# A change to a kernel

A Trainium2 kernel in raw Bass. Each change is traced through the code before it is run; then its result is given, and at the end why.

## The inputs

From the reference program:

~~~python
D_MODEL = 1024
BATCH = 1
SEQ = 512
DEPTH = 2
DEC_BATCH = 1
DEC_SEQ = 256
PAST_LEN = 128
GRID_W = 64
HEAD_DIM = 64
D_MIX = D_MODEL
A_HEADS = 4
A_DIM = A_HEADS * HEAD_DIM
A_LORA_W = 32
A_LORA_A = 32
A_LORA_G = 64
B_HEADS = 8
B_DIM = B_HEADS * HEAD_DIM
NA_KH_MAX = 8
NA_KW = 16
C_DIM = D_MIX - A_DIM - B_DIM
C_GROUPS = C_DIM // HEAD_DIM
HY_ORDER = 2
HY_BANDS = 16
HY_EMB = 1 + 2 * HY_BANDS
HY_FF = 64
HY_FAST_DECAY_PCT = 0.3
HY_SLOW_DECAY_PCT = 1.5
HY_TARGET = 1e-2
D_FF = 2816
NORM_EPS = 1e-5
GN_EPS = 64e-5
A_COLS = 3 * A_DIM + 2 * A_LORA_W + 2 * A_LORA_A + A_LORA_G
B_COLS = 3 * B_DIM
C_COLS = (HY_ORDER + 1) * C_DIM
N_PROJ = A_COLS + B_COLS + C_COLS
kernel_name = 'hybrid_bidir_rwkv7_natten2d_hyena_encoder'
~~~

The reference program's inputs, by name, type and shape:

~~~text
x_prompt: float32 [1, 512, 1024]
x_sample: float32 [1, 256, 1024]
norm_ffn1: float32 [2, 1024]
ffn1_w_in: float32 [2, 1024, 5632]
ffn1_w_out: float32 [2, 2816, 1024]
norm_mix: float32 [2, 1024]
w_in: float32 [2, 1024, 3264]
rwkv_mu: float32 [2, 960]
rwkv_w0: float32 [2, 2, 256]
rwkv_w_up: float32 [2, 2, 32, 256]
rwkv_a0: float32 [2, 2, 256]
rwkv_a_up: float32 [2, 2, 32, 256]
rwkv_g_up: float32 [2, 64, 256]
rwkv_k_k: float32 [2, 256]
rwkv_k_a: float32 [2, 256]
rwkv_r_k: float32 [2, 4, 64]
rwkv_ln_g: float32 [2, 256]
rwkv_ln_b: float32 [2, 256]
na_rpb: float32 [2, 8, 15, 31]
na_out_norm: float32 [2, 512]
hy_conv_w: float32 [2, 3, 768]
hy_conv_b: float32 [2, 768]
hy_ff_w1: float32 [2, 33, 64]
hy_ff_b1: float32 [2, 64]
hy_ff_w2: float32 [2, 64, 64]
hy_ff_b2: float32 [2, 64]
hy_ff_w3: float32 [2, 64, 1024]
hy_sin_freq: float32 [2, 64]
hy_bias: float32 [2, 2, 256]
hy_out_norm: float32 [2, 256]
w_out: float32 [2, 1024, 1024]
norm_ffn2: float32 [2, 1024]
ffn2_w_in: float32 [2, 1024, 5632]
ffn2_w_out: float32 [2, 2816, 1024]
final_norm: float32 [1024]
~~~

## The kernel

This version passes the check below. Parts that the changes do not touch are left out, as marked.

~~~python
from contextlib import ExitStack
import numpy as np
import concourse.bass as bass
from concourse import mybir
F32 = mybir.dt.float32
F32R = mybir.dt.float32r
BF16 = mybir.dt.bfloat16
ACT = mybir.ActivationFunctionType
ALU = mybir.AluOpType
AX = mybir.AxisListType
P = 128
LAYERS = 2
D = 1024
KT = D // P
SEQ, DEC = 512, 256
T = SEQ + DEC
SEGS = [(0, SEQ), (SEQ, DEC)]
HALF = T // 2
FF = 2816
FT = FF // P
HD = 64
GRID = 64
A_DIM, B_DIM, C_DIM = 256, 512, 256
A_TILES, C_TILES, QK_TILES, V_TILES = 8, 6, 8, 4
PROJ_TILES = A_TILES + C_TILES + QK_TILES + V_TILES
OUT_TILES = D // P
# ... lines 27 to 30 left out
RAWS, SPLITS = 3, 4
USES = FF_USES + PROJ_TILES + OUT_TILES + FF_USES
CH = 64
CHUNKS = T // CH
HB = CHUNKS // 2
# ... lines 36 to 41 left out
NEG = -1e30
PAIRS, QUADS = 4, 12
KEYS = 256
# ... lines 45 to 50 stand in the diff
         ("na_out_norm", 4), ("hy_conv_w", 18), ("hy_conv_b", 6), ("hy_out_norm", 2),
         ("hy_ff_b1", 1), ("hy_ff_b2", 1), ("hy_sin_freq", 1), ("final_norm", 8)]
POFF = {}
# ... lines 54 to 70 left out
HCOLS = [("forward", 2560), ("inverse", 2560), ("decay", 1536), ("z", 768)]
# ... lines 72 to 76 left out
TAP_TILES = [(0, 1, 2, 3), (4, 5)]
# ... lines 78 to 86 left out
    t0 = 256 * (g % 2) + g // 2 if g < 4 else SEQ + g - 4
    return slice(t0, t0 + 255, 2)
HOFF = {}
NHY = 0
for _name, _n in HCOLS:
    HOFF[_name] = NHY
# ... lines 93 to 95 left out
        self.sem, self.count, self.sent = sem, {k: i + 1 for i, k in enumerate(keys)}, 0
        assert len(self.count) == len(keys)
    def at(self, *key):
        return self.sem, self.count[key]
    def inc(self, *key):
        self.sent += 1
        assert self.count[key] == self.sent, (key, self.count[key], self.sent)
        return self.sem, 1
def build(nc, xT, wa, par_d, small_d, const_d, hy_d, hw_d, bias_d, outT):
    v_rows = nc.dram_tensor("v_rows", (LAYERS, T, B_DIM), F32).ap()
    cqk = nc.dram_tensor("conv_q_k", (LAYERS, C_TILES + QK_TILES, P, T), F32).ap()
    kern_d = nc.dram_tensor("kern_rows", (LAYERS, 3, P, 4, 512), F32).ap()
    with ExitStack() as ctx:
        def sem(name):
            return ctx.enter_context(nc.semaphore(name))
        ctx.enter_context(nc.sbuf_tensor("fence", [P, 212000], mybir.dt.uint8))
        class Region:
            def __init__(self, at, end):
                self.at, self.end = (at + 31) // 32 * 32, end
            def __call__(self, name, shape, dtype=F32):
                t = nc.alloc_sbuf_tensor_at(name, shape, dtype, offset=self.at)
                self.at += (4 * int(np.prod(shape[1:])) + 31) // 32 * 32
                assert self.at <= self.end, (name, self.at, self.end)
                return t
        LIMIT = 229368
        TILE = 4 * T
# ... lines 122 to 127 left out
        eps = fix("eps", [P, 3])
# ... lines 129 to 132 left out
        Z = fix.at
        Z_SPLIT = Z + 2 * KT * TILE
        Z_MIXED = Z_SPLIT + 2 * SPLITS * 4 * KT * P
        Z_AFTER = Z_MIXED + OUT_TILES * TILE
# ... lines 137 to 139 left out
        wh, wl = [wsp(n, [P, SPLITS, KT, P], F32R) for n in ["wh", "wl"]]
# ... lines 141 to 169 left out
        mixed = nc.alloc_sbuf_tensor_at("mixed", [P, OUT_TILES, T], F32, offset=Z_MIXED)
        rw = Region(Z_MIXED + 2 * TILE, LIMIT)
        kk = rw("kk", [P, 2, T])
# ... lines 173 to 175 left out
        pa = rw("pa", [P, A_TILES, T])
# ... lines 177 to 187 left out
        tmp = Region(tmp_at, LIMIT)("tmp", [P, 4, T])
# ... lines 189 to 195 left out
        NR = rb("NR", [P, CHUNKS, 3, CH])
        Q = rb("Q", [P, CHUNKS, 2, CH])
        M2X = rb("M2X", [P, CHUNKS, 2, CH])
        sq_a = rb("sq_a", [P, CHUNKS, CH])
        DEAD = rb.at
        second = per_d(1)
# ... lines 202 to 232 stand in the diff
        ps = ctx.enter_context(nc.psum_tensor("ps", [P, 8, 512], F32))
        s_const, s_par = sem("const_loaded"), sem("par_loaded")
        s_x = [sem(f"x_half_loaded{i}") for i in range(2)]
        s_hz, s_hy = sem("filter_inputs_loaded"), sem("hyena_tables_loaded")
        s_dec, s_tab = sem("decay_loaded"), [sem(f"fold_table_loaded{i}") for i in range(2)]
        s_kst, s_kl = sem("kernel_stored"), sem("kernel_loaded")
        s_wa = [sem(f"w_tile_loaded{i}") for i in range(RAWS)]
        s_whi, s_w = sem("w_high_ready"), sem("w_split_ready")
        s_sq, s_acc, s_sum, s_root = sem("norm_squares"), sem("norm_squares_added"), sem("norm_sums"), sem("norm_root")
        s_hhi, s_h, s_rtp, s_rt = sem("h_high_ready"), sem("h_split_ready"), sem("root_turned"), sem("root_by_token")
        s_gu, s_gate, s_up, s_silu, s_mul, s_ahi, s_act = (sem(n) for n in (
            "gate_up_ready", "gate_scaled", "up_scaled", "silu_done", "gated", "act_high_ready", "act_split_ready"))
        s_mhi, s_m, s_fin = sem("mixed_high_ready"), sem("mixed_split_ready"), sem("final_ready")
        s_fo, s_xup = sem("out_product_ready"), sem("x_updated")
        s_pj, s_raw, s_mixd = sem("proj_ready"), sem("raw_copied"), sem("raw_mixed")
        s_qk, s_qkc, s_vc = sem("qkv_ready"), sem("qk_scaled"), sem("v_scaled")
        s_vstep, s_astep = sem("vector_step"), sem("scalar_step")
# ... lines 250 to 256 stand in the diff
        s_zero, s_eps, s_out = sem("pads_zeroed"), sem("eps_set"), sem("stored")
        s_spill, s_back, s_clear = sem("x_spilled"), sem("x_back"), sem("eye_placed")
        L = range(LAYERS)
        DI = [(d, i) for d in range(2) for i in range(2)]
        BATCH = 11
        CHAIN_AT = {0: 2, 1: 3, 2: 4, 3: 5, 4: 6, 6: 7}
        TAIL_AT = {(2, 8): ("read", 0, 0), (2, 9): ("read", 0, 1), (3, 0): ("mean", 0, 0), (3, 1): ("mean", 0, 1),
# ... lines 264 to 267 left out
        def k_rp():
# ... lines 269 to 272 left out
            for q in range(4):
                for s in range(BATCH):
                    for f in range(2):
                        out += [("b", q, s, f)]
                        if s == 5 and q < 3:
                            out += [("lora", q + 1, f)]
                        if f == 0 and q == 2 and s in CHAIN_AT:
# ... lines 280 to 287 stand in the diff
            exps = lambda q: [(n, q) for n in ("expE", "expL", "expN")]
            out += [("sig", 0)] + exps(0)
            for q in range(4):
                for s in range(BATCH):
                    for f in range(2):
                        if s in ACT_STAGES:
                            out += [("b", q, s, f)]
                        if f == 0 and q == 3 and s in (0, 1):
                            out += [("osq", 0, s)]
                        if f == 0 and q == 3 and s in (2, 3):
                            out += [("oroot", 0, s - 2)]
                    if s == 5 and q < 3:
                        out += [("sig", q + 1)]
                    if s == 7 and q < 3:
# ... lines 302 to 308 stand in the diff
                out += [("ksq", i), ("kmax", i), ("vt", i), ("kk", i)]
            out += [("cum", 0), ("keys", 0), ("feat_ab", 0), ("feat", 0)]
            for q in range(4):
                for s in range(BATCH):
# ... lines 313 to 325 left out
                        out += [("rk", s - 2)]
                    if q == 3 and s in (4, 5):
                        out += [("onorm", 0, s - 4)]
# ... lines 329 to 336 stand in the diff
                job = FILTER_AT[u]
                if job[0] == "taps":
                    out += [("taps", job[1], job[3] + i) for i in range(2)]
# ... lines 340 to 376 left out
        rp, ra_, rv = (Events(sem(n), layer_keys(k)) for n, k in
# ... lines 378 to 384 left out
        def cs(name, p0=0, p1=P):
            return cst[p0:p1, COFF[name]:COFF[name] + dict(CCOLS)[name]]
# ... lines 387 to 391 left out
        def bank(b, n=512):
            return ps[:, b, 0:n]
        def units(b):
            return ps[:, b, 0:HALF].rearrange("p (c t) -> p c t", t=CH)
# ... lines 396 to 406 left out
        def half_cols(t, i, f):
            return t[:, i, f * HB:(f + 1) * HB, :]
        def forward(trig, a, g):
# ... lines 410 to 414 left out
        def columns(ap, rows):
            return ap.rearrange("p (c r) -> p c r", r=rows)
        def quad_columns(ap, g):
            if g < 4:
                return grid(ap[:, 0:SEQ], 8)[:, 16 * g:16 * g + 32, :]
            return grid(ap[:, SEQ:T], 4)
        def v_of(l, hd, g, kt):
            slot = (use_base(l, 1) + A_TILES + C_TILES + QK_TILES + hd // 2) % SPLITS
            v0 = P * slot + HD * (hd % 2)
            return vwin[:, V_OF[g][kt], v0:v0 + HD] if g < 4 else vdec[:, kt, v0:v0 + HD]
        def chain(d, s):
# ... lines 426 to 434 left out
        def use_base(l, part):
            return USES * l + [0, FF_USES, FF_USES + PROJ_TILES, FF_USES + PROJ_TILES + OUT_TILES][part]
# ... lines 437 to 470 left out
        def _(sp):
# ... lines 472 to 485 left out
            for l in L:
                for u in range(0 if l else 1, FF_USES + 3):
                    load_tile(USES * l + u)
                sp.wait_ge(s_xup, x_count(l, 0) + FF_OUTS)
                sp.dma_start(outT, x[:, :, :]).then_inc(s_spill, 16)
                for u in range(FF_USES + 3, FF_USES + A_TILES + 5):
                    load_tile(USES * l + u)
                for n in range(C_TILES + QK_TILES):
                    if n < C_TILES:
                        sp.wait_ge(s_mixd, 14 * l + A_TILES + n + 1)
                    else:
                        sp.wait_ge(s_qkc, 8 * l + n - C_TILES + 1)
                    sp.dma_start(cqk[l, n], stage[n % STAGES][:, :]).then_inc(s_st[n % STAGES], 16)
# ... lines 499 to 501 left out
                for tt in range(6):
                    sp.wait_ge(s_vc, 6 * l + tt + 1)
                    sp.dma_start(v_rows[l, P * tt:P * tt + P, :], vst[:, tt % 2, :]).then_inc(s_vst[tt % 2], 16)
                for i in range(STAGES):
                    n = C_TILES + QK_TILES - STAGES + i
                    sp.wait_ge(*stored(l, n))
                for i in range(2):
                    sp.wait_ge(s_vst[i], 48 * (l + 1))
                def load_bias(k):
                    n = QUADS * l + k
                    if k >= BIASES:
# ... lines 513 to 542 stand in the diff
                for u in range(FF_USES + PROJ_TILES + RAWS, USES):
                    if l + 1 < LAYERS and u == USES - FF_USES // 2:
                        sp.wait_ge(s_h, 8 * 3 * (l + 1))
                        load_params(l + 1)
                    load_tile(USES * l + u)
            sp.wait_ge(s_fin, 1)
            sp.dma_start(outT, hout[:, :, :]).then_inc(s_out, 16)
            sp.wait_ge(s_out, 16)
        @block.gpsimd
        def _(pool):
            def load_decay(s):
                g = TAP_TILES[s]
                pool.dma_start(dec[:, 0:len(g), :].rearrange("p g c -> p (g c)"),
                               hy_d[:, HOFF["decay"] + 256 * g[0]:HOFF["decay"] + 256 * g[0] + 256 * len(g)]).then_inc(s_dec, 16)
# ... lines 557 to 581 left out
            for l in L:
# ... lines 583 to 585 left out
                pool.dma_start(hz[0:33, :], hy_d[0:33, HOFF["z"]:HOFF["z"] + T]).then_inc(s_hz, 16)
# ... lines 587 to 603 left out
                for o in range(2):
                    for j, a in enumerate(FOLD_ORDER):
                        pool.wait_ge(*hv.at(l, "dft", o, a))
                        ya, yb = yab[:, j % 2, 0, :], yab[:, j % 2, 1, :]
                        pool.tensor_tensor(sums[:, a, 0, :], ya, yb, ALU.add)
# ... lines 609 to 614 stand in the diff
                return pe.matmul(out, lhsT, rhs, start=start, stop=stop)
            def mm3(out, lhs, rhs, start, stop):
                mm(out, lhs[0], rhs[0], start, False)
                mm(out, lhs[0], rhs[1], False, False)
                return mm(out, lhs[1], rhs[0], False, stop)
            def norm():
                pe.wait_ge(s_acc, 7 * (norms[0] + 1))
                for f in range(2):
                    mm(bank(6 + f, HALF), cs("ones"), rstd[:, f * HALF:(f + 1) * HALF]).then_inc(s_sum, 1)
                norms[0] += 1
            def tile_in(n):
                pe.wait_ge(s_w, n + 1)
                return wh[:, n % SPLITS, :, :], wl[:, n % SPLITS, :, :]
            def w_k(w, c):
                return w[0][:, c, :], w[1][:, c, :]
            def h_k(c, cols):
                return hh[:, c, cols], hl[:, c, cols]
# ... lines 632 to 765 left out
            def batch(l, q, s, f):
                i, c0, o, F = q % 2, f * HB, 4 * f, feat[q % 2]
# ... lines 768 to 810 left out
                m.then_inc(*rp.inc(l, "b", q, s, f))
            def lora(l, q, f):
# ... lines 813 to 818 left out
                mm(bank(ab, tn), small[arow, lo:lo + P], pa[arow, 6, t0:t0 + tn]).then_inc(*rp.inc(l, "lora", q, f))
            def chain_step(l, d, s, b):
                pe.wait_ge(*rv.at(l, "state", d, s - 1))
                for i in range(2):
                    for c, col in chain(d, s - 1):
                        for hd in range(2):
                            r = slice(64 * hd, 64 * hd + 64)
                            m = mm(ps[r, b, (2 * i + col) * CH:(2 * i + col + 1) * CH], trans[d][r, i, c, :],
                                   state[r, i, c, :])
# ... lines 828 to 839 stand in the diff
                    m = mm(units(banks[f]), cs("blk"), half_cols(olocal[d], i, f))
                m.then_inc(*rp.inc(l, "mean", d, i))
            def var(l, d, i, *banks):
                pe.wait_ge(*ra_.at(l, "osq", d, i))
                for f in range(2):
                    m = mm(bank(banks[f], HALF), cs("blk"), tmp[:, 2 * i, f * HALF:(f + 1) * HALF])
                m.then_inc(*rp.inc(l, "var", d, i))
            def between(l, q, s):
                if q == 2 and s in CHAIN_AT:
                    chain_step(l, 0, CHAIN_AT[s], 1 if s == 6 else 3)
                if q == 2 and s == 8:
                    pe.wait_ge(*rv.at(l, "state", 0, 7))
                    pe.wait_ge(*rv.at(l, "b", 2, 7, 1))
                    read(l, 0, 0, 3, 7)
                if q == 2 and s == 9:
                    pe.wait_ge(*rv.at(l, "oread", 0, 0))
                    read(l, 0, 1, 3, 7)
                if q == 3 and s in (0, 1):
                    if s == 0:
                        pe.wait_ge(*rv.at(l, "b", 2, 10, 1))
                        pe.wait_ge(*ra_.at(l, "b", 2, 10, 1))
                    else:
                        pe.wait_ge(*rv.at(l, "ocen", 0, 0))
                    mean(l, 0, s, 3, 7)
                if q == 3 and s in (2, 3):
                    pe.wait_ge(*rv.at(l, "ocen", 0, 1))
# ... lines 866 to 899 left out
            def conv_proj(l):
# ... lines 901 to 903 left out
                for i in range(C_TILES):
# ... lines 905 to 907 left out
                    if i == 4:
                        pe.wait_ge(*rv.at(l, "vt", 1))
                        pe.wait_ge(*ra_.at(l, "tanh"))
# ... lines 911 to 913 left out
            def rwkv(l):
                pe.wait_ge(s_clear, l + 1)
                for q in range(4):
                    pe.wait_ge(*rv.at(l, "feat", q))
                    for s in range(BATCH):
                        if (q, s) == (2, 7):
                            pe.wait_ge(*rv.at(l, "state", 0, 7))
                        if (q, s) == (2, 10):
                            pe.wait_ge(*rv.at(l, "oread", 0, 1))
                        if (q, s) == (3, 7):
                            pe.wait_ge(*ra_.at(l, "gate", 0))
                        if (q, s) == (3, 10):
                            pe.wait_ge(*ra_.at(l, "gate", 1))
                        for f in range(2):
                            batch(l, q, s, f)
                            if (q, s, f) == (2, 5, 0):
                                pe.wait_ge(*rv.at(l, "state", 0, 6))
                            if s == 5 and q < 3:
                                lora(l, q + 1, f)
                            if f == 0:
                                between(l, q, s)
# ... lines 935 to 949 stand in the diff
                    pe.wait_ge(s_g3, gns[0] - 1)
                for f in range(2):
                    m = mm(bank(2 * (gns[0] % 2) + f, HALF), cs("blk"), sqb[:, gns[0] % 2, f * HALF:(f + 1) * HALF])
                m.then_inc(s_g2, 1)
                gns[0] += 1
            def hyena(l):
# ... lines 956 to 963 left out
                for o in range(2):
                    if o == 0:
                        pe.wait_ge(*hv.at(l, "tr", 4))
                        pe.wait_ge(*ha.at(l, "tr", 5))
                        pe.wait_ge(s_hy, 32 * (l + 1))
# ... lines 969 to 1016 left out
            def attention(l):
                def scores(k):
                    hp_, g0 = QUAD_OF[k]
                    n = QUADS * l + k
                    if n >= 2:
                        pe.wait_ge(s_sm, n - 1)
# ... lines 1023 to 1028 left out
                def turn(k):
                    n = QUADS * l + k
                    pe.wait_ge(s_pn, n + 1)
                    for a in range(2):
                        if n:
                            pe.wait_ge(s_tc[a], n)
                        for j in range(4):
                            m = pe.transpose(ps[:, 4 + a, P * j:P * j + P],
                                             sc[:, n % SCB, 2 * a + j // 2, P * (j % 2):P * (j % 2) + P], cs("ident"))
                        m.then_inc(s_tr, 1)
                def weigh(k):
                    hp_, g0 = QUAD_OF[k]
# ... lines 1041 to 1064 stand in the diff
                    if i >= 2:
                        pe.wait_ge(s_qkc, 8 * l + i - 1)
                    for s, (t0, tn) in enumerate(SEGS):
                        for c in range(KT):
                            m = mm3(bank(2 * (i % 2) + s, tn), w_k(w, c), h_k(c, slice(t0, t0 + tn)), c == 0, c == KT - 1)
# ... lines 1070 to 1084 stand in the diff
                    w = tile_in(use_base(l, 2) + m_)
                    for f in range(2):
                        v = 2 * m_ + f
                        if v >= 4:
                            pe.wait_ge(s_xup, x_count(l, 2) + v - 3)
                        cols = slice(f * HALF, (f + 1) * HALF)
# ... lines 1091 to 1096 left out
            for l in L:
                pe.wait_ge(s_par, 32 * (l + 1))
                ffn(l, 0)
                for i in range(A_TILES):
                    proj(l, i)
# ... lines 1102 to 1109 stand in the diff
                mix_out(l)
                ffn(l, 1)
            norm()
        @block.scalar
        def _(sa):
            A = sa.activation
# ... lines 1116 to 1130 left out
            def split_to(n):
                while split[0] <= min(n, LAYERS * USES - 1):
                    t = split[0]
                    sa.wait_ge(s_wa[t % RAWS], 16 * (t // RAWS + 1))
                    if t >= SPLITS:
                        sa.wait_ge(*tile_used(t - SPLITS))
# ... lines 1137 to 1139 left out
            def square(m, ready):
                if ready:
                    sa.wait_ge(s_xup, ready)
                if m >= 2:
                    sa.wait_ge(s_acc, 7 * norms[0] + max(m - 2, 1))
                A(sqb[:, m % 2, :], x[:, m, :], ACT.Square).then_inc(s_sq, 1)
# ... lines 1146 to 1245 left out
            def osq(l, d, i):
                sa.wait_ge(*rv.at(l, "ocen", d, i))
                A(tmp[:, 2 * i, :], olocal[d][:, i, :, :].rearrange("p c t -> p (c t)"), ACT.Square)\
                    .then_inc(*ra_.inc(l, "osq", d, i))
            def oroot(l, d, i, *banks):
                sa.wait_ge(*rp.at(l, "var", d, i))
                parts = [(slice(f * HALF, (f + 1) * HALF), bank(banks[f], HALF)) for f in range(2)]
                inverse_root(tmp[:, 2 * i + 1, :], parts, eps[:, 1:2], 1.0).then_inc(*ra_.inc(l, "oroot", d, i))
            def kroot(l, i):
# ... lines 1255 to 1257 left out
                inverse_root(tmp[:, 2, :], [(slice(0, T), tmp[:, 2, :])], eps[:, 2:3], float(HD))\
                    .then_inc(*ra_.inc(l, "kroot", i))
            def conv_proj(l, cap):
                for i in range(C_TILES):
                    split_to(min(use_base(l, 1) + A_TILES + i + 2, cap))
                    if i == 0:
                        sa.wait_ge(s_mixd, 14 * l + A_TILES)
                        A(pa[0:64, 7, :], pa[0:64, 7, :], ACT.Sigmoid)
                        A(pa[0:64, 6, :], pa[0:64, 6, :], ACT.Tanh).then_inc(*ra_.inc(l, "tanh"))
                        sa.wait_ge(s_rtp, l + 1)
                        sa.copy(rtok[:, :], ps[:, 7, 0:6]).then_inc(s_rt, 1)
                    if i in (1, 3):
                        kroot(l, i // 2)
            def rwkv(l):
                for q in range(4):
                    for s in range(BATCH):
                        for f in range(2):
# ... lines 1275 to 1278 left out
                            if f == 0 and q == 3 and s in (2, 3):
                                oroot(l, 0, s - 2, 3, 7)
                        if s == 5 and q < 3:
                            sigmoids(l, q + 1)
                        if s == 7 and q < 3:
                            exps(l, q + 1)
                        if q == 3 and s in (6, 8):
# ... lines 1286 to 1297 stand in the diff
                    sa.wait_ge(s_g4, n - 1)
                A(sqb[:, n % 2, :], mixed[:, tile, :], ACT.Square).then_inc(s_g1, 1)
                gns[0] += 1
            def gn_root(n):
                sa.wait_ge(s_g2, n + 1)
                inverse_root(sqb[:, n % 2, :], halves(2 * (n % 2)), eps[:, 0:1], 1.0).then_inc(s_g3, 1)
            def hyena(l):
                for g in range(6):
                    if g >= 2:
                        gn(g)
                    if g % 2:
                        sa.wait_ge(*hp.at(l, "tr", g))
                        sa.copy(vx[:, g, :, :].rearrange("p a c -> p (a c)"), bank(5)).then_inc(*ha.inc(l, "tr", g))
# ... lines 1311 to 1313 left out
                for o in range(2):
                    for j, a in enumerate(FOLD_ORDER):
# ... lines 1316 to 1318 left out
                        sa.copy(odd[:, j % 2, :], bank(2 * (j % 2) + 1)).then_inc(*ha.inc(l, "odd", o, a))
            def qkv(l, cap):
# ... lines 1321 to 1329 left out
                for tt in range(6):
                    sa.wait_ge(s_qk, 14 * l + 8 + tt + 1)
                    if tt > 1:
                        sa.wait_ge(s_vst[tt % 2], 48 * l + 16 * (tt // 2))
                    A(vst[:, tt % 2, :], bank(tt % 2), ACT.Copy, scale=rtok[:, tt:tt + 1]).then_inc(s_vc, 1)
            def attention(l):
                def exps(k):
                    n = QUADS * l + k
                    b = n % SCB
                    sa.wait_ge(s_sm, n + 1)
# ... lines 1340 to 1342 left out
                def turned(k):
                    n = QUADS * l + k
                    sa.wait_ge(s_tr, 2 * n + 2)
                    sa.copy(pT[:, n % 2, 1, :], bank(5)).then_inc(s_tc[1], 1)
                def weighed(k):
                    hp_, g0 = QUAD_OF[k]
# ... lines 1349 to 1356 stand in the diff
                        turned(k - 2)
                    if k >= 3:
                        weighed(k - 3)
            def high_mixed(l, tiles):
                for k in tiles:
                    sa.copy(mh[:, k, :], mixed[:, k, :]).then_inc(s_mhi, 1)
# ... lines 1363 to 1384 left out
            for l in L:
                cap_b = use_base(l, 2) - 1
                norm()
                ffn(l, 0, cap_b)
                norm()
                for i in range(A_TILES):
                    split_to(min(use_base(l, 1) + i + 2, cap_b))
# ... lines 1392 to 1398 stand in the diff
                hyena(l)
                use_log_exp()
                for i in range(2):
# ... lines 1402 to 1409 left out
        def _(ve):
# ... lines 1411 to 1414 left out
            M, AD, SU = ALU.mult, ALU.add, ALU.subtract
# ... lines 1416 to 1462 left out
            def filters(l, unit):
# ... lines 1464 to 1480 left out
                if job and job[0] == "taps":
                    _, o, s, p0 = job
                    ve.wait_ge(s_dec, 16 * (2 * l + 1 + s))
                    g0 = TAP_TILES[s][0]
# ... lines 1485 to 1565 left out
            def scale_qk(l, i):
# ... lines 1567 to 1569 left out
                scale = HD ** -0.5 if i < 4 else 1.0
# ... lines 1571 to 1680 left out
            def features(l, q, second):
                d, i = divmod(q, 2)
                F = feat[q % 2]
# ... lines 1684 to 1721 left out
            def state_step(l, d, s, b):
                ve.wait_ge(*rp.at(l, "chain", d, s))
                for c, col in chain(d, s):
                    pcol = [p for p, q in chain(d, s - 1) if q == col][0]
                    got = ps[:, b, 0:256].rearrange("p (i q t) -> p i q t", i=2, q=2)[:, :, col, :]
                    de = pc[d][:, :, pcol].unsqueeze(2).broadcast_to([P, 2, CH])
                    step(TT(state[:, :, c, :], got, de, M))
                    m = TT(state[:, :, c, :], state[:, :, c, :], inject[d][:, :, pcol, :], AD)
                m.then_inc(*rv.inc(l, "state", d, s))
            def oread(l, d, i, *banks):
                ve.wait_ge(*rp.at(l, "read", d, i))
                ve.wait_ge(*ra_.at(l, "b", 2 * d + i, BATCH - 1, 1))
                for f in range(2):
                    m = TT(half_cols(olocal[d], i, f), half_cols(olocal[d], i, f), units(banks[f]), AD)
                m.then_inc(*rv.inc(l, "oread", d, i))
            def ocen(l, d, i, *banks):
                ve.wait_ge(*rp.at(l, "mean", d, i))
                ve.wait_ge(*rv.at(l, "oread", d, i))
                for f in range(2):
                    m = TT(half_cols(olocal[d], i, f), half_cols(olocal[d], i, f), units(banks[f]), SU)
                m.then_inc(*rv.inc(l, "ocen", d, i))
            def onorm(l, d, i):
                ve.wait_ge(*ra_.at(l, "oroot", d, i))
                o = flat(olocal[d][:, i, :, :])
                step(TT(o, o, tmp[:, 2 * i + 1, :], M))
                if d == 0:
                    m = TS(mixed[:, i, :], o, prm("rwkv_ln_g", i), prm("rwkv_ln_b", i), M, AD)
                else:
                    step(TS(o, o, prm("rwkv_ln_g", i), prm("rwkv_ln_b", i), M, AD))
                    m = TT(mixed[:, i, :], mixed[:, i, :], o, AD)
                m.then_inc(*rv.inc(l, "onorm", d, i))
# ... lines 1753 to 1758 left out
            def rwkv(l):
                for n in range(C_TILES + QK_TILES - STAGES, C_TILES + QK_TILES):
                    ve.wait_ge(*stored(l, n))
                for q in range(4):
                    for s in range(BATCH):
# ... lines 1764 to 1782 left out
                        if q == 3 and s in (4, 5):
# ... lines 1784 to 1786 left out
                            onorm(l, 0, s - 4)
                            ve.wait_ge(*rv.at(l, "onorm", 0, s - 4))
                            TT(mixed[:, s - 4, :], mixed[:, s - 4, :], ksum[:, s - 4, :], AD)
# ... lines 1790 to 1807 stand in the diff
                gns[0] += 1
            def hyena(l):
                for g in range(6):
# ... lines 1811 to 1817 left out
                for o in range(2):
                    kcol = slice(256 * o, 256 * o + 256)
                    for j, a in enumerate(FOLD_ORDER):
# ... lines 1821 to 1823 left out
                        TT(xab[:, 1, :], bank(b), odd[:, j % 2, :], SU).then_inc(*hv.inc(l, "take", o, a))
# ... lines 1825 to 1854 left out
            def attention(l):
                def smooth(k):
                    hp_, g0 = QUAD_OF[k]
                    n = QUADS * l + k
                    b = n % SCB
                    ve.wait_ge(s_bias[n % BIASES], 16 * (n // BIASES + 1))
                    ve.wait_ge(s_sc, n + 1)
                    if n >= SCB:
                        ve.wait_ge(s_tr, 2 * (n - SCB + 1))
# ... lines 1864 to 1868 left out
                    TS(nmax[:, b, :], rmax[:, b, :], -1.0, None, M).then_inc(s_sm, 1)
# ... lines 1870 to 1877 left out
                def turned(k):
                    n = QUADS * l + k
                    ve.wait_ge(s_tr, 2 * n + 1)
                    if n >= 2:
                        ve.wait_ge(s_pv, n - 1)
                    ve.tensor_copy(pT[:, n % 2, 0, :], bank(4)).then_inc(s_tc[0], 1)
# ... lines 1884 to 1893 stand in the diff
                        split_to(use_base(l, 2))
                    ve.wait_ge(s_mhi, 8 * l + k + 1)
                    TT(ml[:, k, :], mixed[:, k, :], mh[:, k, :].bitcast(F32), SU).then_inc(s_m, 1)
                for m in range(OUT_TILES):
                    split_to(use_base(l, 2) + m + 2)
# ... lines 1899 to 1905 left out
            ve.memset(eps[:, 1:2], GN_EPS).then_inc(s_eps, 1)
# ... lines 1907 to 1916 left out
            for l in L:
# ... lines 1918 to 1936 left out
                for i in range(QK_TILES):
# ... lines 1938 to 1942 left out
                        keys(l, 0)
                    if i in (3, 4):
# ... lines 1945 to 1951 stand in the diff
                ve.wait_ge(s_back, 16 * (l + 1))
                mix_out(l)
# ... lines 1954 to 1956 left out
            for c in range(KT):
# ... lines 1958 to 1991 left out
    for s, (t0, tn) in enumerate(SEGS):
# ... lines 1993 to 2003 left out
def bias_layout(rpb):
    out = np.full((LAYERS, QUADS, P, 2, 2, KEYS), NEG, np.float32)
    for n, (pair, g0) in enumerate(QUAD_OF):
        for e in range(2):
            rows = 8 if g0 < 4 else 4
# ... lines 2009 to 2017 left out
            got = rpb[:, 2 * pair:2 * pair + 2, kr - qr + 7, np.clip(kc - qc + 15, 0, 30)]
# ... lines 2019 to 2059 left out
    out.update(wa=np.stack(wa), par=np.stack(par), small=np.stack(small),
               const=constants(), hyc=hyena_constants(), hyw=np.stack(hw), bias=bias_layout(a["na_rpb"]))
# ... lines 2062 to 2073 left out
~~~

## The check

Each version is built for the chip and then run in the instruction-level simulator with its race detector on. The run must end, and the outputs must be finite and agree with the reference within bounds. A version can fail by a data race, a semaphore race, a deadlock, NaN or inf, wrong values, a read of memory that it has not written, or a refusal by the build. The simulator fills memory that was never written with NaN and refuses most reads of bytes that still belong to an earlier tile. The race detector takes semaphore waits and drains, with what follows from them, as order. Queue order serves between TensorE's matmuls and transposes, except in the row-tile case below; on another engine it does not order a compute instruction's write after an earlier compute instruction's read, whatever the distance. It also counts as data races, when nothing orders them, two engines on one PSUM bank and 32-partition quadrant, reads included; two matmuls from different row tiles of one tiling mode into one bank and quadrant; and two Pool instructions in which different Q7 cores both read or both write the same 16 partitions, the cores being counted from each operand's start partition. A wait on an engine's compute instruction covers its earlier compute instructions. Most reads of SBUF or PSUM bytes last written under another tensor's name are refused, padding included.

## Change 1, to the kernel above

~~~diff
--- before.py
+++ after.py
@@ -45,6 +45,8 @@
 KEY_BASE = [0, 64, 192, 256, 512, 512]
 V_OF = [(0, 1), (4, 5), (5, 6), (2, 3)]
 V_COLUMN = [0, 16, 32, 48, 8, 24, 40]
+TAIL_ITEMS = [("chain", s) for s in range(2, 8)] + [(n, i, f) for n in ("read", "mean", "var") for i in range(2) for f in range(2)]
+TAIL_DONE = len(TAIL_ITEMS) // 2
 QUAD_OF = [(hp, 4) for hp in range(PAIRS)] + [(hp, g) for hp in range(PAIRS) for g in (0, 2)]
 PCOLS = [("norm_ffn1", 8), ("norm_mix", 8), ("norm_ffn2", 8), ("rwkv_mu", 8), ("rwkv_w0", 4), ("rwkv_a0", 4),
          ("rwkv_k_k", 2), ("rwkv_k_a", 2), ("rwkv_r_k", 2), ("rwkv_ln_g", 2), ("rwkv_ln_b", 2),
@@ -202,31 +204,31 @@
         state = rb("state", [P, 2, CHUNKS, CH])
         trans, inject, query, olocal = zip(first, second)
         ALPHA, RHO, EYE, BETA = range(4)
-        aft = Region(Z_AFTER, LIMIT)
+        aft = Region(Z_AFTER + 2 * TILE, LIMIT)
         conv = aft("conv", [P, C_TILES, T])
         q_at = aft.at
-        qT = aft("qT", [P, 4, T])
-        kT = aft("kT", [P, 4, T])
-        vdec = aft("vdec", [P, 2, 512])
+        SCB, BIASES = 3, 3
+        sc = aft("sc", [P, SCB, 4, KEYS])
+        pT = aft("pT", [P, 2, 2, 512])
+        rmax, nmax, ssum, rsum = [aft(n, [P, SCB, 4]) for n in ["rmax", "nmax", "ssum", "rsum"]]
         assert aft.at <= tmp_at
-        na = Region(Z, Z_MIXED)
-        SCB, BIASES = 3, 4
+        xq = Region(16544, 16544 + KT * TILE)
+        qT = xq("qT", [P, 4, T])
+        vdec = xq("vdec", [P, 2, 512])
+        na = Region(Z, DEAD)
+        kT = na("kT", [P, 4, T])
         bias = na("bias", [P, BIASES, 4, KEYS])
         vwin = na("vwin", [P, 7, 512])
-        assert na.at <= DEAD
-        sc = na("sc", [P, SCB, 4, KEYS])
-        pT = na("pT", [P, 2, 2, 512])
-        rmax, nmax, ssum, rsum = [na(n, [P, SCB, 4]) for n in ["rmax", "nmax", "ssum", "rsum"]]
-        hy = Region(na.at, Z_MIXED)
+        hy = Region(DEAD, Z_MIXED)
         ftab = hy("ftab", [P, 2, 10, P])
         gtab = hy("gtab", [P, 2, 1280])
-        hy1 = Region(Z, na.at)
+        hy1 = Region(Z, DEAD)
         sums = hy1("sums", [P, 3, 2, 512])
         odd = hy1("odd", [P, 2, 512])
         kern = nc.alloc_sbuf_tensor_at("kern", [P, 3, 2, 2, 512], F32, offset=16544)
         hy3 = Region(q_at, LIMIT)
         vx = hy3("vx", [P, 6, 2, 256])
-        zt = hy3("zt", [P, 6, 256])
+        zt = nc.alloc_sbuf_tensor_at("zt", [P, 6, 256], F32, offset=Z_AFTER)
         xab = hy3("xab", [P, 2, 512])
         uv = hy3("uv", [P, 2, 2, 512])
         yab = hy3("yab", [P, 2, 2, 512])
@@ -250,7 +252,7 @@
         s_bias = [sem(f"bias_loaded{i}") for i in range(BIASES)]
         s_vst, s_vw = [sem(f"v_rows_stored{i}") for i in range(2)], sem("v_windows_loaded")
         s_st = [sem(f"tile_stored{i}") for i in range(STAGES)]
-        s_ql, s_cl = sem("q_k_v_loaded"), sem("conv_loaded")
+        s_ql, s_vd, s_cl = sem("q_k_loaded"), sem("v_decode_loaded"), sem("conv_loaded")
         s_sc, s_sm, s_pr, s_pn = sem("scores_ready"), sem("scores_biased"), sem("exp_done"), sem("probs_normed")
         s_tr, s_tc, s_pv, s_pvc = sem("probs_turned"), [sem(f"turned_copied{a}") for a in range(2)], sem("attn_out"), sem("attn_out_copied")
         s_g1, s_g2, s_g3, s_g4 = sem("gnorm_squares"), sem("gnorm_sums"), sem("gnorm_root"), sem("gnorm_done")
@@ -280,8 +282,7 @@
                             out += [("chain", 0, CHAIN_AT[s])]
                         if f == 0 and (q, s) in TAIL_AT:
                             out += [TAIL_AT[q, s]]
-            out += [("chain", 1, s) for s in range(2, 8)]
-            return out + [(n, 1, i) for n in ("read", "mean", "var") for i in range(2)]
+            return out + [("chain", 1, t[1]) if t[0] == "chain" else (t[0], 1) + t[1:] for t in TAIL_ITEMS]
         ACT_STAGES = (2, 3, 4, 5, 7, 8, 10)
         def k_ra():
             out = [("tanh",)] + [("kroot", i) for i in range(2)]
@@ -302,7 +303,8 @@
                         out += exps(q + 1)
                     if q == 3 and s in (6, 8):
                         out += [("gate", (s - 6) // 2)]
-            return out + [(n, 1, i) for n in ("osq", "oroot") for i in range(2)]
+            out += [("osq", 1, 0), ("osq", 1, 1), ("oln", 1, 0, 0), ("oln", 1, 0, 1), ("oroot", 1, 0)]
+            return out + [("oln", 1, 1, 0), ("oln", 1, 1, 1), ("oroot", 1, 1)]
         def k_rv():
             out = []
             for i in range(2):
@@ -329,8 +331,8 @@
                 if q == 1:
                     out += [("state", 0, 1)]
             out += [("state", 1, s) for s in range(1, 8)]
-            out += [(n, 1, i) for n in ("oread", "ocen", "onorm") for i in range(2)]
-            return out + [("done", i) for i in range(2)]
+            out += [(n, 1, i, f) for n in ("oread", "ocen") for i in range(2) for f in range(2)]
+            return out + [(n,) + k for i in range(2) for n, k in (("onorm", (1, i)), ("done", (i,)))]
         def k_fp():
             out = []
             for u in sorted(FILTER_AT):
@@ -513,30 +515,34 @@
                         sp.wait_ge(s_sm, n - BIASES + 1)
                     sp.dma_start(bias[:, n % BIASES, :, :].rearrange("p u k -> p (u k)"), bias_d[l, k])\
                         .then_inc(s_bias[n % BIASES], 16)
+                q0, k0 = C_TILES, C_TILES + 4
+                sp.wait_ge(*rv.at(l, "oread", 0, 1))
+                sp.dma_start(kT[:, :, :], cqk[l, k0:k0 + 4].rearrange("n p t -> p n t")).then_inc(s_ql, 16)
+                sp.wait_ge(*rv.at(l, "b", 2, BATCH - 1, 1))
+                sp.dma_start(qT[:, :, :], cqk[l, q0:q0 + 4].rearrange("n p t -> p n t")).then_inc(s_ql, 16)
+                sp.wait_ge(*rv.at(l, "onorm", 0, 1))
+                for k in range(BIASES):
+                    load_bias(k)
                 sp.wait_ge(*rv.at(l, "b", 3, BATCH - 1, 1))
                 sp.wait_ge(*ra_.at(l, "b", 3, BATCH - 1, 1))
-                q0, k0 = C_TILES, C_TILES + 4
-                sp.dma_start(qT[:, :, :], cqk[l, q0:q0 + 4].rearrange("n p t -> p n t")).then_inc(s_ql, 16)
-                sp.dma_start(kT[:, :, :], cqk[l, k0:k0 + 4].rearrange("n p t -> p n t")).then_inc(s_ql, 16)
-                load_bias(0)
-                sp.dma_start(vdec[:, :, :], v_rows[l, SEQ:T].rearrange("(n p) e -> p n e", p=P)).then_inc(s_ql, 16)
-                for k in range(1, BIASES):
-                    load_bias(k)
+                sp.dma_start(vdec[:, :, :], v_rows[l, SEQ:T].rearrange("(n p) e -> p n e", p=P)).then_inc(s_vd, 16)
                 for t in (0, 1, 2, 3, 4, 5, 6):
                     c0 = V_COLUMN[t]
                     sp.dma_start(vwin[:, t, :], v_rows[l, 0:SEQ].rearrange("(r c) e -> c r e", c=GRID)[c0:c0 + 16, :, :])\
                         .then_inc(s_vw, 16)
-                sp.dma_start(conv[:, :, :], cqk[l, 0:C_TILES].rearrange("n p t -> p n t")).then_inc(s_cl, 16)
+                for k in range(BIASES, QUADS):
+                    load_bias(k)
+                    if k == 6:
+                        sp.dma_start(conv[:, :, :], cqk[l, 0:C_TILES].rearrange("n p t -> p n t")).then_inc(s_cl, 16)
+                sp.wait_ge(*rv.at(l, "done", 1))
+                for t, n in ((ftab[:, :, :, :].rearrange("p a b c -> p (a b c)"), "forward"),
+                             (gtab[:, :, :].rearrange("p a b -> p (a b)"), "inverse")):
+                    sp.dma_start(t, hy_d[:, HOFF[n]:HOFF[n] + dict(HCOLS)[n]]).then_inc(s_hy, 16)
                 sp.wait_ge(s_kst, 96 * (l + 1))
+                sp.wait_ge(s_pv, QUADS * l + 4)
+                sp.wait_ge(s_sm, QUADS * (l + 1))
                 sp.dma_start(kern[:, :, :, :, :].rearrange("p a k t c -> p a (k t c)"),
                              kern_d[l].rearrange("a p k c -> p a (k c)")).then_inc(s_kl, 16)
-                sp.wait_ge(*rv.at(l, "done", 1))
-                for k in range(BIASES, QUADS):
-                    load_bias(k)
-                    if k == BIASES:
-                        for t, n in ((ftab[:, :, :, :].rearrange("p a b c -> p (a b c)"), "forward"),
-                                     (gtab[:, :, :].rearrange("p a b -> p (a b)"), "inverse")):
-                            sp.dma_start(t, hy_d[:, HOFF[n]:HOFF[n] + dict(HCOLS)[n]]).then_inc(s_hy, 16)
                 sp.wait_ge(s_spill, 16 * (l + 1))
                 sp.wait_ge(*hv.at(l, "dft", 1, FOLD_ORDER[-1]))
                 sp.dma_start(x[:, :, :], outT).then_inc(s_back, 16)
@@ -609,6 +615,7 @@
                         pool.tensor_tensor(sums[:, a, 1, :], ya, yb, ALU.subtract).then_inc(*hq.inc(l, "sums", o, a))
         @block.tensor
         def _(pe):
+            pe_last = [None]
             norms = [0]
             gns = [0]
             def mm(out, lhsT, rhs, start=True, stop=True):
@@ -828,12 +835,38 @@
                 m.then_inc(*rp.inc(l, "chain", d, s))
             def read(l, d, i, *banks):
                 for f in range(2):
-                    c0 = f * HB
-                    for c in range(HB):
-                        for hd in range(2):
-                            r = slice(64 * hd, 64 * hd + 64)
-                            m = mm(ps[r, banks[f], CH * c:CH * c + CH], state[r, i, c0 + c, :], query[d][r, i, c0 + c, :])
-                m.then_inc(*rp.inc(l, "read", d, i))
+                    read_half(l, d, i, f, banks[f])
+                pe_last[0].then_inc(*rp.inc(l, "read", d, i))
+            def read_half(l, d, i, f, b):
+                for c in range(HB):
+                    for hd in range(2):
+                        r = slice(64 * hd, 64 * hd + 64)
+                        pe_last[0] = mm(ps[r, b, CH * c:CH * c + CH], state[r, i, f * HB + c, :], query[d][r, i, f * HB + c, :])
+            def tail_item(l, n):
+                t = TAIL_ITEMS[n]
+                if t[0] == "chain":
+                    chain_step(l, 1, t[1], 7)
+                    return
+                kind, i, f = t
+                if kind == "read":
+                    if i + f == 0:
+                        pe.wait_ge(*rv.at(l, "state", 1, 7))
+                    else:
+                        pe.wait_ge(*rv.at(l, "oread", 1, *TAIL_ITEMS[n - 1][1:]))
+                    read_half(l, 1, i, f, 7)
+                    pe_last[0].then_inc(*rp.inc(l, "read", 1, i, f))
+                elif kind == "mean":
+                    pe.wait_ge(*rv.at(l, "oread", 1, 1, 1))
+                    if i + f:
+                        pe.wait_ge(*rv.at(l, "ocen", 1, *TAIL_ITEMS[n - 1][1:]))
+                    mm(units(7), cs("blk"), half_cols(olocal[1], i, f)).then_inc(*rp.inc(l, "mean", 1, i, f))
+                else:
+                    pe.wait_ge(*ra_.at(l, "osq", 1, i))
+                    if i + f:
+                        pe.wait_ge(*ra_.at(l, "oln", 1, *TAIL_ITEMS[n - 1][1:]))
+                    else:
+                        pe.wait_ge(*rv.at(l, "ocen", 1, 1, 1))
+                    mm(bank(7, HALF), cs("blk"), tmp[:, 2 * i, f * HALF:(f + 1) * HALF]).then_inc(*rp.inc(l, "var", 1, i, f))
             def mean(l, d, i, *banks):
                 pe.wait_ge(*rv.at(l, "oread", d, i))
                 for f in range(2):
@@ -935,15 +968,6 @@
                 for f in range(2):
                     pe.wait_ge(*rv.at(l, "b", 3, BATCH - 1, f))
                     pe.wait_ge(*ra_.at(l, "b", 3, BATCH - 1, f))
-                for s in range(2, 8):
-                    chain_step(l, 1, s, 0)
-                pe.wait_ge(*rv.at(l, "state", 1, 7))
-                for i in range(2):
-                    read(l, 1, i, 2 * i, 2 * i + 1)
-                for i in range(2):
-                    mean(l, 1, i, 4 + 2 * i, 5 + 2 * i)
-                for i in range(2):
-                    var(l, 1, i, 2 * i, 2 * i + 1)
             def gnorm():
                 pe.wait_ge(s_g1, gns[0] + 1)
                 if gns[0] > 1:
@@ -1041,24 +1065,29 @@
                     n = QUADS * l + k
                     for a in range(2):
                         pe.wait_ge(s_tc[a], n + 1)
-                    if n >= 2:
-                        pe.wait_ge(s_pvc, n - 1)
+                    if n:
+                        pe.wait_ge(s_pvc, n)
+                    pe.wait_ge(s_vd, 16 * (l + 1))
                     if g0 < 4:
                         pe.wait_ge(s_vw, 112 * (l + 1))
                     for e in range(2):
                         for kt in range(2):
                             j = 2 * e + kt
                             for a in range(2):
-                                m = mm(ps[64 * a:64 * a + 64, 6 + n % 2, P * e:P * e + P], v_of(l, 2 * hp_ + a, g0 + e, kt),
+                                m = mm(ps[64 * a:64 * a + 64, 6, 256 * (n % 2) + P * e:256 * (n % 2) + P * e + P], v_of(l, 2 * hp_ + a, g0 + e, kt),
                                        pT[:, n % 2, a, P * j:P * j + P], kt == 0, kt == 1)
                     m.then_inc(s_pv, 1)
                 for k in range(QUADS + 3):
                     if k < QUADS:
                         scores(k)
+                    if 2 * k < len(TAIL_ITEMS):
+                        tail_item(l, 2 * k)
                     if 2 <= k < QUADS + 2:
                         turn(k - 2)
                     if k >= 3:
                         weigh(k - 3)
+                    if 2 * k < len(TAIL_ITEMS):
+                        tail_item(l, 2 * k + 1)
             def qkv(l):
                 for i in range(QK_TILES):
                     w = tile_in(use_base(l, 1) + A_TILES + C_TILES + i)
@@ -1070,15 +1099,23 @@
                     m.then_inc(s_qk, 1)
                 pe.wait_ge(s_qkc, 8 * (l + 1))
                 assert SPLITS == V_TILES
-                for i in range(V_TILES):
-                    tile_in(use_base(l, 1) + A_TILES + C_TILES + QK_TILES + i)
-                for tt in range(6):
-                    if tt >= 2:
-                        pe.wait_ge(s_vc, 6 * l + tt - 1)
+                v0 = use_base(l, 1) + A_TILES + C_TILES + QK_TILES
+                def rows_of(tt, s0, s1):
                     for c in range(KT):
-                        m = mm3(bank(tt % 2).rearrange("p (j m) -> p j m", m=P), h_k(c, slice(P * tt, P * tt + P)),
-                                (wh[:, :, c, :], wl[:, :, c, :]), c == 0, c == KT - 1)
-                    m.then_inc(s_qk, 1)
+                        m = mm3(ps[:, tt % 2, P * s0:P * s1].rearrange("p (j m) -> p j m", m=P),
+                                h_k(c, slice(P * tt, P * tt + P)), (wh[:, s0:s1, c, :], wl[:, s0:s1, c, :]), c == 0, c == KT - 1)
+                    return m
+                assert v0 % 2 == 0
+                for i in range(2):
+                    s0 = (v0 + 2 * i) % SPLITS
+                    tile_in(v0 + 2 * i + 1)
+                    for tt in range(2):
+                        m = rows_of(tt, s0, s0 + 2)
+                        if i:
+                            m.then_inc(s_qk, 1)
+                for tt in range(2, 6):
+                    pe.wait_ge(s_vc, 6 * l + tt - 1)
+                    rows_of(tt, 0, SPLITS).then_inc(s_qk, 1)
                 pe.wait_ge(s_vc, 6 * (l + 1))
             def mix_out(l):
                 for m_ in range(OUT_TILES):
@@ -1102,8 +1139,7 @@
                 conv_proj(l)
                 qkv(l)
                 rwkv(l)
-                pe.wait_ge(*ra_.at(l, "oroot", 1, 1))
-                pe.wait_ge(s_ql, 48 * (l + 1))
+                pe.wait_ge(s_ql, 32 * (l + 1))
                 attention(l)
                 pe.wait_ge(s_cl, 16 * (l + 1))
                 hyena(l)
@@ -1286,12 +1322,8 @@
                             i = (s - 6) // 2
                             sa.wait_ge(*rp.at(l, "gate", i))
                             for f, (t0, tn) in enumerate(SEGS):
-                                m = sa.copy(kk[:, i, t0:t0 + tn], bank(3 + 4 * f, tn))
+                                m = sa.copy(pa[:, i, t0:t0 + tn], bank(3 + 4 * f, tn))
                             m.then_inc(*ra_.inc(l, "gate", i))
-                for i in range(2):
-                    osq(l, 1, i)
-                for i in range(2):
-                    oroot(l, 1, i, 2 * i, 2 * i + 1)
             def gn(tile):
                 n = gns[0]
                 if n > 1:
@@ -1349,8 +1381,28 @@
                     n = QUADS * l + k
                     rows = 8 if g0 < 4 else 4
                     sa.wait_ge(s_pv, n + 1)
-                    sa.copy(quad_columns(mixed[:, 2 + hp_, :], g0), columns(ps[:, 6 + n % 2, 0:256], rows)).then_inc(s_pvc, 1)
+                    got = ps[:, 6, 256 * (n % 2):256 * (n % 2) + 256]
+                    sa.copy(quad_columns(mixed[:, 2 + hp_, :], g0), columns(got, rows)).then_inc(s_pvc, 1)
+                def logs(i, f):
+                    sa.wait_ge(*rp.at(l, "var", 1, i, f))
+                    A(tmp[:, 2 * i + 1, f * HALF:(f + 1) * HALF], bank(7, HALF), ACT.Ln, bias=eps[:, 1:2], scale=1.0)\
+                        .then_inc(*ra_.inc(l, "oln", 1, i, f))
+                def root(i):
+                    sa.wait_ge(*ra_.at(l, "oln", 1, i, 1))
+                    A(tmp[:, 2 * i + 1, :], tmp[:, 2 * i + 1, :], ACT.Exp, scale=-0.5).then_inc(*ra_.inc(l, "oroot", 1, i))
+                def square(i):
+                    sa.wait_ge(*rv.at(l, "ocen", 1, i, 1))
+                    A(tmp[:, 2 * i, :], olocal[1][:, i, :, :].rearrange("p c t -> p (c t)"), ACT.Square)\
+                        .then_inc(*ra_.inc(l, "osq", 1, i))
+                V0 = TAIL_ITEMS.index(("var", 0, 0)) // 2
                 for k in range(QUADS + 3):
+                    if k in (V0 - 1, V0):
+                        square(k - V0 + 1)
+                    if k in (V0 + 1, V0 + 2):
+                        logs(k - V0 - 1, 1)
+                        root(k - V0 - 1)
+                    if k in (V0, V0 + 1):
+                        logs(k - V0, 0)
                     if k < QUADS:
                         exps(k)
                     if 2 <= k < QUADS + 2:
@@ -1392,7 +1444,6 @@
                 conv_proj(l, cap_b)
                 qkv(l, cap_b)
                 rwkv(l)
-                sa.wait_ge(*rv.at(l, "done", 1))
                 use_log_exp()
                 attention(l)
                 sa.wait_ge(s_pvc, QUADS * (l + 1))
@@ -1790,18 +1841,26 @@
                     if q == 1:
                         first_state(l, 0)
                 first_state(l, 1)
-                for s in range(2, 8):
-                    state_step(l, 1, s, 0)
-                for i in range(2):
-                    oread(l, 1, i, 2 * i, 2 * i + 1)
-                for i in range(2):
-                    ocen(l, 1, i, 4 + 2 * i, 5 + 2 * i)
-                for i in range(2):
-                    onorm(l, 1, i)
-                for i in range(2):
-                    ve.wait_ge(*rv.at(l, "onorm", 1, i))
-                    ve.wait_ge(*ra_.at(l, "gate", i))
-                    TT(mixed[:, i, :], mixed[:, i, :], kk[:, i, :], M).then_inc(*rv.inc(l, "done", i))
+            def tail_item(l, n):
+                t = TAIL_ITEMS[n]
+                if t[0] == "chain":
+                    state_step(l, 1, t[1], 7)
+                    return
+                kind, i, f = t
+                o = half_cols(olocal[1], i, f)
+                if kind == "read":
+                    ve.wait_ge(*rp.at(l, "read", 1, i, f))
+                    ve.wait_ge(*ra_.at(l, "b", 2 + i, BATCH - 1, 1))
+                    TT(o, o, units(7), AD).then_inc(*rv.inc(l, "oread", 1, i, f))
+                if kind == "mean":
+                    ve.wait_ge(*rp.at(l, "mean", 1, i, f))
+                    ve.wait_ge(*rv.at(l, "oread", 1, i, f))
+                    TT(o, o, units(7), SU).then_inc(*rv.inc(l, "ocen", 1, i, f))
+            def tail_end(l, i):
+                onorm(l, 1, i)
+                ve.wait_ge(*rv.at(l, "onorm", 1, i))
+                ve.wait_ge(*ra_.at(l, "gate", i))
+                TT(mixed[:, i, :], mixed[:, i, :], pa[:, i, :], M).then_inc(*rv.inc(l, "done", i))
             def gn(tile, gain, c):
                 ve.wait_ge(s_g3, gns[0] + 1)
                 STT(mixed[:, tile, :], mixed[:, tile, :], prm(gain, c), sqb[:, gns[0] % 2, :], M, M).then_inc(s_g4, 1)
@@ -1884,10 +1943,16 @@
                 for k in range(QUADS + 2):
                     if k < QUADS:
                         smooth(k)
+                    if 2 * k < len(TAIL_ITEMS):
+                        tail_item(l, 2 * k)
                     if 1 <= k <= QUADS:
                         normed(k - 1)
                     if k >= 2:
                         turned(k - 2)
+                    if 2 * k < len(TAIL_ITEMS):
+                        tail_item(l, 2 * k + 1)
+                    if k in (TAIL_DONE, TAIL_DONE + 1):
+                        tail_end(l, k - TAIL_DONE)
             def mix_out(l):
                 for k in range(OUT_TILES):
                     if k == 1:
@@ -1945,7 +2010,6 @@
                         features(l, 0, i == 4)
                 split_to(cap_b)
                 rwkv(l)
-                ve.wait_ge(s_ql, 48 * (l + 1))
                 attention(l)
                 ve.wait_ge(s_cl, 16 * (l + 1))
                 hyena(l)
~~~

### Trace

1. Hunks in order.
 - TAIL_ITEMS (6 chain + 12 halves = 18) and TAIL_DONE = 9.
 - Addresses: `aft` moves up 2*TILE. `sc`, `pT` and the small tiles join `aft`; `qT`, `vdec` go to 16544; `kT`, `bias` (3 slots), `vwin` to Z; `hy` starts at DEAD, `zt` at Z_AFTER.
 - Semaphore `s_vd` added.
 - Event lists rp, ra, rv: direction-1 tail split by half.
 - SP: load order and waits.
 - PE: `read_half`, `tail_item`; the serial tail removed; `weigh` uses bank 6 only; tail interleaved in attention; V projection in pairs of tiles.
 - PE main: waits on oroot and on s_ql 48 become s_ql 32.
 - ACT: gate goes to `pa[:, i]`; osq/oroot move into attention; the wait on done(1) is removed.
 - DVE: `tail_item`, `tail_end`; wait on s_ql removed.

2. Sizes. A TILE is 3072 bytes. `xq`: qT 12288 and vdec 4096, ending at 32928, inside the end 41120. `aft`: 6144 + 18432 (conv) + 12288 (sc) + 8192 (pT) + 256 = 45312 past Z_AFTER. The old one was 18432 + 12288 + 12288 + 4096 = 47104 and met `assert aft.at <= tmp_at`, so the new one does. `na`: 12288 + 12288 + 14336 = 38912 below DEAD. DEAD stands after NR 9216, Q 6144, M2X 6144 and sq_a 3072 = 24576, plus what lines 189 to 195 place. If the first `per_d` group is there (`second = per_d(1)` comes after DEAD, and `zip(first, second)` names trans, inject, query, olocal at 6144 each), DEAD is 49152 past Z. Those lines are left out, but that reading fits. `gtab` ends 20480 past DEAD, against 24576 + 6144 of second and state in the same region. The `hy3` buffers after zt keep their addresses: q_at rises 6144 and zt's 6144 leaves.

3. Are live tail operands overwritten? The old version loaded conv, qT, kT and vdec over Z_AFTER..+47104, and kern over 16544..41120, after the b(3,10) waits and before done(1), so no tail operand lay there. The new ranges of `aft` and `xq` lie inside these; `pa[:, 0:2]`, now the gate, is the new tail operand. Conv starts at Z_AFTER + 6144. `kk` starts at Z_MIXED + 2 tiles; if four tiles follow it, pa starts exactly at Z_AFTER and its first two tiles are spared. `zt` is 6*256*4 = 6144 and reuses them in hyena, after done. This fits; lines 173 to 175 are left out.

4. Early loads. kT waits `rv.at(l, "oread", 0, 1)`: on the reading of step 2 it covers trans[0] and inject[0], last used by chain 7 of direction 0, before that event. Bias covers query[0] and olocal[0] and waits onorm(0,1), whose event sits on the last read of olocal[0]. vwin covers NR and Q, after both b(3,10) waits. qT waits rv b(2,10,1) only, without ra. It is 12288 bytes, which equals four [P, CHUNKS, CH] planes: feat[0] by size, last used at q=2. PE reads are covered if DVE's b(2,10,1) waits for PE's b(2,10,1). An ACT read of feat at stage 10 would be uncovered, but `oread` waits for that ACT stage as a writer of olocal, so it looks like an evacuation. No printed line shows a late reader.

5. Is the gate write to pa[:, i] safe? ACT copies at q=3, s=6 and 8 after rp gate. PE has waited `feat` 3, so feature reads are over. The DVE rk reads precede onorm at s=4, 5, and PE's batches by s=6 depend on DVE's earlier stages. The deciding waits are in left-out lines; the printed order favours safety. The read is `TT(mixed, mixed, pa[:, i, :], M)` after ra gate. Closed as far as printed.

6. Removed ACT wait on done(1). ACT writes mixed 2..5 from `weighed`. It guarded kk (tiles 2, 3), which the tail no longer reads. Other users of those bytes finish before b(3,10), which PE waits for before s_pv. mixed 0 and 1 reach ACT's high_mixed after hyena; in each layer gn waits s_g4, posted by DVE after tail_end, which covers done(1).

7. Banks. Scores and turns have 0..5, weigh 6, tail 7. Weigh writes one half of bank 6 while ACT might read the other: `if n: pe.wait_ge(s_pvc, n)` forbids it. Is bank 7 free at chain 2? PE waited gate(1) before (3,10), and ACT's b(3,10) after it. Each chain step waits state(1,s-1), which from s = 3 on read bank 7; the first read waits state(1,7), later reads the previous oread; mean(0,0) waits oread(1,1,1), later means the previous ocen, var(0,0) ocen(1,1,1), later vars the previous oln. No access overlaps. The two hd row tiles write different quadrants. The last logs(1,1) is at ACT k=9; later weighs wait on s_pvc of later ACT work, covering hyena.

8. Event order. V0 = 14//2 = 7. ACT: k=6 square 0; k=7 square 1, logs(0,0); k=8 logs(0,1), root 0, logs(1,0); k=9 logs(1,1), root 1. The list is osq0, osq1, oln00, oln01, oroot0, oln10, oln11, oroot1: equal. DVE: oread at k=3, 4; ocen at k=5, 6; onorm 0, done 0 at k=9; onorm 1, done 1 at k=10: equal. rp follows TAIL_ITEMS.

9. Deadlock? k=0: PE does scores 0, chain 2, then chain 3 waiting state(1,2); DVE does smooth 0, state 2, state 3. It runs. k=6: ACT's square 0 waits ocen(1,0,1), DVE item 11 at k=5; PE reaches mean 11 after weigh 2, needing ACT's turned 2 and weighed 1 of k=4. It runs. k=7: square 1 waits DVE item 13 of k=6; PE's weigh 3 needs ACT turned 3 and weighed 2 of k=5. logs(0,0) waits var(0,0) right after scores 7, needing smooth 5 only. PE's var(0,1) then waits oln(0,0), ACT k=7's head. k=8: logs(1,0) waits item 16 after scores 8; its oln(0,1) came first on ACT. k=9: logs(1,1) waits item 17 after weigh 5, needing ACT k=7. DVE tail_end at 9 and 10 needs only earlier roots. No cycle.

10. SP order: all bias loads, k=3..11, precede the wait on done(1); load 11 needs s_sm 9, smooth 8. smooth 10 is thus not blocked. kern over qT and vdec waits s_sm 12 (all scores read) and s_pv 4 (the four decode quads come first). s_ql: two DMAs, waited at 32(l+1), the full sum.

11. V projection. v0 even is asserted; s0 is 0 then 2 or the reverse, and columns follow slots, which `v_of` uses. The second pair's first matmul clears the bank's written bits; the Trainium skill's PSUM page says bits, not data, are cleared, so the finished first half stays. Increments: 2 + 4 = 6 as before. tt=2 waits s_vc 6l+1, tile 0 evacuated.

12. DVE hazards: oread to ocen is waited; onorm waits oroot, which follows osq, var and ocen. root waits oln(1,i,1), covering the first half too. Ln, bias eps[:,1:2], then Exp at -0.5 is the inverse root, after `use_log_exp()`.

13. Forecast. No fault is found in printed lines. The riskiest new access is the qT load over what appears to be feat[0], closed by `sp.wait_ge(*rv.at(l, "b", 2, BATCH - 1, 1))` if ACT reads no feat; next the gate in pa. A race there is the residual risk. A pass is expected.

Verdict before the run: it passes the check (chance of passing: 80 in 100).

### Result

The version passed the check. It also gave the right result on a Trainium2 chip.

## Why change 1 passed

A near version failed with a data race:

~~~text
PsumBankConflict: PSUM bank conflict (core 0): PE WRITE(ps) and the earlier Activation READ(ps) both use PSUM bank 6, partitions 0-31, and nothing orders them: the earlier instruction is Activation instruction #392 and engine PE is only synchronized with Activation instructions through #391.
Prior Instruction I-25636 : ACT TensorCopy wait:S[attn_out]>=1 out=[dt.float32@mixed_87_set+2048:[[6144, 128], [1, 64], [64, 4]]] in=[dt.float32@ps_set+3072:[[4096, 128], [1, 256]]]  update:S[attn_out_copied]++1
[cut]
~~~

From that version to this one:

~~~diff
--- before.py
+++ after.py
@@ -1066,6 +1066,6 @@
                     for a in range(2):
                         pe.wait_ge(s_tc[a], n + 1)
-                    if n >= 2:
-                        pe.wait_ge(s_pvc, n - 1)
+                    if n:
+                        pe.wait_ge(s_pvc, n)
                     pe.wait_ge(s_vd, 16 * (l + 1))
                     if g0 < 4:
~~~

The easiest break is the move of both attention outputs into one PSUM bank. `weigh` writes `ps[..., 6, 256 * (n % 2) + ...]` and `weighed` copies `ps[:, 6, 256 * (n % 2):256 * (n % 2) + 256]`. Before, `6 + n % 2` put consecutive quads in different banks, so at n >= 2 a wait for copy n - 2 was enough. With bank 7 given to the tail, quads n and n + 1 use different halves of the same bank.

The line that keeps it right is `if n: pe.wait_ge(s_pvc, n)`. Before quad n is written, all n earlier copies must be finished.

The near version kept `if n >= 2` and `s_pvc, n - 1`, so n = 1 had no such wait. Its message names bank 6, partitions 0-31, with an Activation read waiting on `attn_out` >= 1 and taking 256 columns from element 3072. That is 6 * 512, so it is the copy of quad 0. The unnamed PE write is likely quad 1's, at columns 256 to 511: the columns differ but the bank is shared.

The deciding rule is the check's, matched by the message: two engines on one PSUM bank and quadrant need an order, reads included. The Trainium skill's PSUM page agrees, and says a collision also occurs at disjoint columns on the chip.

The trace in hindsight. The forecast was right. Step 7 decided it: it saw the write to one half of bank 6 against the ACT read of the other, and closed it with `if n: pe.wait_ge(s_pvc, n)`. The last step ranked the qT load as riskiest; the near run shows that bank 6 was a real risk too. 

Steps 2, 3, 4, 5 and 6 leaned on left-out lines: the layout before NR, the tiles between `kk` and `pa`, the readers of feat, the waits around the gate, and other users of mixed. Step 7's banks for scores are also unprinted. The pass settles those doubts for the checker; the separate chip run gave the right result but does not prove each order.

To carry over. When two alternating PSUM outputs are moved from two banks into halves of one, recheck the reuse wait: the next write must wait for the immediately preceding copy, because the conflict goes by bank and quadrant, not by column.
